# Forward pass of a mixed-attention transformer with routed experts and conditioned layers

A Trainium2 kernel in Tile, and a series of changes to it. Each change is traced through the code, then its result is given.

The kernel keeps the 256-token activations feature-major in SBUF and runs one mixer, a cross-attention, a routed expert block and two conditioned layers. The function `wtile` brings a weight block in by a DMA from the sync queue, splits it into a high and a low F32R part on ScalarE and VectorE, and `mm3` adds three products per chunk in PSUM. Side work (`ada_tiles`, `mem_kv`, `ctx_chain`) is written as Python generators, and `fill` places a chosen number of their steps between the main steps. Tiles of one tag share the pool's slots and are first written in code order; a slot is handed on when all accesses to its tile are done, and semaphores between the engines follow from the recorded reads and writes.

## The inputs

The reference program's inputs, by name, type and shape:

~~~text
x: float32 [1, 256, 1024]
mem: float32 [1, 256, 1024]
norm_mix: float32 [1, 1024]
w_in: float32 [1, 1024, 3080]
b_forget: float32 [1, 8]
norm_fox_out: float32 [1, 512]
norm_sb_out: float32 [1, 512]
w_out: float32 [1, 1024, 1024]
norm_xattn: float32 [1, 1024]
norm_mem: float32 [1, 1024]
w_xq: float32 [1, 1024, 1024]
w_xkv: float32 [1, 1024, 2048]
w_xo: float32 [1, 1024, 1024]
norm_ffn: float32 [1, 1024]
w_router_group: float32 [1, 1024, 4]
b_router_group: float32 [1, 4]
w_router_expert: float32 [1, 1024, 16]
b_router_expert: float32 [1, 16]
w_exp_gate: float32 [1, 16, 1024, 256]
w_exp_up: float32 [1, 16, 1024, 256]
w_exp_down: float32 [1, 16, 256, 1024]
norm_final: float32 [1024]
c_2: float32 [1, 1024]
ctx_2: float32 [1, 256, 1024]
c_ctx_2: float32 [1024]
norm1_g_2: float32 [2, 1024]
norm2_g_2: float32 [2, 1024]
w_ada_2: float32 [2, 1024, 6144]
b_ada_2: float32 [2, 6144]
w_in_2: float32 [2, 1024, 2560]
w_out_2: float32 [2, 1024, 1024]
attn_sink_2: float32 [2, 4]
conv_w_2: float32 [2, 31, 1, 256]
conv_b_2: float32 [2, 256]
conv_ln_g_2: float32 [2, 256]
conv_ln_b_2: float32 [2, 256]
diff_lq1_2: float32 [2, 32]
diff_lk1_2: float32 [2, 32]
diff_lq2_2: float32 [2, 32]
diff_lk2_2: float32 [2, 32]
diff_subln_g_2: float32 [2, 64]
na_rpb_2: float32 [2, 4, 15, 31]
w_gate_2: float32 [2, 1024, 2816]
w_up_2: float32 [2, 1024, 2816]
w_down_2: float32 [2, 2816, 1024]
final_g_2: float32 [1024]
~~~

## The kernel

This version passes the check below. Parts that the changes do not touch are left out, as marked.

~~~python
import math
import numpy as np
import concourse.bass as bass
import concourse.tile as tile
from concourse import mybir
F32 = mybir.dt.float32
F32R = mybir.dt.float32r
BF = mybir.dt.bfloat16
I32 = mybir.dt.int32
AF = mybir.ActivationFunctionType
ALU = mybir.AluOpType
AX = mybir.AxisListType
PS = bass.MemoryType.PSUM
P = 128
D = 1024
T = 256
KC = 8
NEG = -1e30
EPS = 1e-6
FF = 2816
NF = FF // P
LATE = 1500
PSW = dict(reuse_waits="tile")
FSPLIT = (((0, 8), (8, 8), (16, 6)), ((0, 12), (12, 10)))
_CONST = ["ident", "ntri", "tri", "perm_a", "perm_c", "blk64"]
def _constants():
# ... lines 27 to 31 left out
    def perm(dim):
        h = dim // 2
        m = np.zeros((P, P), np.float32)
        for o in range(P):
            b, r = divmod(o, dim)
            if r < h:
                m[b * dim + r + h, o] = -1.0
            else:
                m[b * dim + r - h, o] = 1.0
        return m
# ... lines 42 to 52 left out
    dmask = np.tile(dm, (2, 4))
    def rope(dim):
        t = np.arange(T)
        row = (t // 64).astype(np.float32)
        col = (t % 64).astype(np.float32)
        nf = dim // 4
        inv = (10000.0 ** (-np.arange(nf, dtype=np.float32) / nf)).astype(np.float32)
        ang = np.concatenate([row[:, None] * inv, col[:, None] * inv], axis=-1)
        cs_, sn_ = np.cos(ang), np.sin(ang)
        idx = np.arange(P) % (dim // 2)
        return cs_.T[idx].astype(np.float32), sn_.T[idx].astype(np.float32)
# ... lines 64 to 71 left out
NBASE = P * len(_CONST) + 134
NCONST = NBASE + 4 * T
NMASK = 3 * P + T
def _pack(w, cw):
    k, n = w.shape
    kc = k // P
    a = w.reshape(kc, P, n // cw, cw).transpose(2, 1, 0, 3)
    return np.ascontiguousarray(a).reshape(n // cw, P, kc * cw)
def _fm(v):
    return np.ascontiguousarray(v.reshape(-1, P).T)
def _act(x):
    return np.ascontiguousarray(x.reshape(T, KC, P).transpose(2, 1, 0)).reshape(P, KC * T)
_SMALL = {}
def _layout(inp):
    g = {k: np.asarray(v) for k, v in inp.items()}
    out = {}
    out["x"] = _act(g["x"][0])
    out["mem"] = _act(g["mem"][0])
    out["ctx"] = _act(g["ctx_2"][0])
    out["const"] = _constants()
    cols, off = [], 0
    def put(name, a):
        nonlocal off
        a = np.ascontiguousarray(a).reshape(P, -1)
        _SMALL[name] = (off, a.shape[1])
        off += a.shape[1]
        cols.append(a)
    def rep(v):
        return np.broadcast_to(np.asarray(v).reshape(1, -1), (P, np.asarray(v).size))
# ... lines 101 to 110 left out
    for l in range(2):
# ... lines 112 to 120 left out
        put(f"subln_{l}", np.tile(g["diff_subln_g_2"][l], 2))
# ... lines 122 to 139 left out
    for l in range(2):
        out[f"w_ada_{l}"] = _pack(g["w_ada_2"][l], 256)
        out[f"w_in2_{l}"] = _pack(g["w_in_2"][l][:, pin], 256)
        out[f"w_out2_{l}"] = _pack(g["w_out_2"][l][pout], 256)
# ... lines 144 to 150 left out
class Net:
    marks = None
    def __init__(self, nc, tc, ins, out, small):
        self.nc, self.tc, self.ins, self.out, self.small_at = nc, tc, ins, out, small
        self.n_ev = 0
    cur = ""
    def mark(self, label):
        if label[:1] != "+":
            self.cur = label
        if self.marks is not None:
            self.marks.append((self.nc.next_id(), label))
    def sm(self, name, i=None, n=1):
        o, w = self.small_at[name]
        if i is None:
            return self.small[:, o:o + w]
        return self.small[:, o + i:o + i + n]
    def cst(self, name):
        i = _CONST.index(name)
        return self.const[:, i * P:(i + 1) * P]
    @staticmethod
    def kt(t, n=T):
        return t.rearrange("p (k n) -> p k n", n=n)
    def mm(self, ps, a, b, start, stop):
        self.nc.tensor.matmul(ps, a, b, start=start, stop=stop, skip_group_check=True)
    def bank(self, pool, name):
        return pool.tile([P, 512], F32, name=name)
    def act_pair(self, pool, n=KC, tag="x", w=T):
        return tuple(pool.tile([P, n, w], F32R, name=tag + s) for s in "hl")
    def evict(self, out, ps):
        self.n_ev += 1
        if self.n_ev % 2:
            self.nc.scalar.copy(out, ps)
        else:
            self.nc.vector.tensor_copy(out, ps)
    def split(self, hi, lo, src):
        self.nc.scalar.copy(hi, src)
        self.nc.vector.tensor_sub(lo, src, hi.bitcast(F32))
    def wtile(self, src, kc, cw):
        nc = self.nc
        raw = self.wraw.tile([P, 2048], F32, name="wraw")
        nc.sync.dma_start(raw[:, :kc * cw], src)
        w = []
        for k0 in range(0, kc, kc // 2):
            n = kc // 2 * cw
            r = raw[:, k0 * cw:k0 * cw + n]
            hi = self.whi.tile([P, 1024], F32R, name="whi")
            lo = self.wlo.tile([P, 1024], F32R, name="wlo")
            nc.scalar.copy(hi[:, :n], r)
            nc.vector.tensor_sub(lo[:, :n], r, hi[:, :n].bitcast(F32))
            hv, lv = self.kt(hi[:, :n], cw), self.kt(lo[:, :n], cw)
            w += [(hv[:, k], lv[:, k]) for k in range(kc // 2)]
        return w
    def mm3(self, ps, a, b, first, last):
        self.mm(ps, a[0], b[0], first, False)
        self.mm(ps, a[0], b[1], False, False)
        self.mm(ps, a[1], b[0], False, last)
    def fgemm(self, pss, w, act, shared=False):
        n = len(w)
        for k, (h, l) in enumerate(w):
            for c, ps in enumerate(pss):
                cs = slice(c * P, c * P + P)
                self.mm3(ps, (h[:, cs], l[:, cs]), (act[0][:, k], act[1][:, k]), k == 0 and not (shared and c), k == n - 1)
    def fpair(self, w, act, pool=None):
        ps = self.bank(*(pool or (self.ps_mm, "mm")))
        self.fgemm([ps[:, 0:T], ps[:, T:2 * T]], w, act, True)
        return ps
    def tpair(self, w, act):
        ps = self.bank(self.ps_mm, "mm")
        for k, wk in enumerate(w):
            for tt in range(2):
                ts = slice(tt * P, tt * P + P)
                self.mm3(ps[:, tt * T:(tt + 1) * T], (act[0][:, k, ts], act[1][:, k, ts]), wk, k == 0 and tt == 0, k == len(w) - 1)
        return ps
    def rstd(self, ps, inv):
        nc = self.nc
        a = self.st.tile([P, T], F32, name="rs_a")
        y = self.st.tile([P, T], F32, name="rs_y")
        u = self.st.tile([P, T], F32, name="rs_u")
        nc.scalar.activation(u, ps, AF.Ln, scale=inv, bias=self.eps)
        nc.scalar.activation(y, u, AF.Exp, scale=-0.5)
        nc.vector.tensor_scalar(a, ps, -0.5 * inv, -0.5 * EPS, op0=ALU.mult, op1=ALU.add)
        nc.vector.tensor_mul(u, a, y)
        nc.vector.tensor_mul(u, u, y)
        nc.vector.scalar_tensor_tensor(y, u, 1.5, y, op0=ALU.add, op1=ALU.mult)
        return y
    def sumsq(self, x, kc, lhs):
        nc = self.nc
        ps = self.bank(self.ps_t, "pt")[:, :T]
        for h in range(0, kc, 2):
            n = min(2, kc - h)
            sq = self.kt(self.sq.tile([P, 2 * T], F32, name="sq")[:, :n * T])
            nc.scalar.activation(sq, x[:, h:h + n], AF.Square)
            parts = [sq[:, i] for i in range(n)]
            if h + 2 < kc:
                red = self.sq.tile([P, T], F32, name="red")
                nc.vector.tensor_add(red, parts[0], parts[1])
                parts = [red]
            for i, p in enumerate(parts):
                self.mm(ps, lhs, p, h == 0 and i == 0, h + 2 >= kc and i == n - 1)
        return ps
    def norm(self, x, kc, gain, act, keep=None):
        nc = self.nc
        r = self.rstd(self.sumsq(x, kc, self.ones), 1.0 / (kc * P))
        for h in range(0, kc, 2):
            y = self.kt(self.yt.tile([P, 2 * T], F32, name="y"))
            for k in range(2):
                nc.vector.scalar_tensor_tensor(y[:, k], x[:, h + k], gain(h + k), r, op0=ALU.mult, op1=ALU.mult)
            if act is not None:
                self.split(act[0][:, h:h + 2], act[1][:, h:h + 2], y)
            if keep is not None:
                keep(h, y)
    def norm_mod(self, x, gs, sh, act):
        nc = self.nc
        r = self.rstd(self.sumsq(x, KC, self.ones), 1.0 / D)
        for k in range(KC):
            y = self.yt.tile([P, T], F32, name="ym")
            hi, lo = act[0][:, k], act[1][:, k]
            nc.vector.scalar_tensor_tensor(y, x[:, k], gs(k), r, op0=ALU.mult, op1=ALU.mult)
            nc.scalar.activation(hi, y, AF.Identity, bias=sh(k))
            nc.vector.scalar_tensor_tensor(lo, y, sh(k), hi.bitcast(F32), op0=ALU.add, op1=ALU.subtract)
    def norm_out(self, x, gain):
        nc = self.nc
        r = self.rstd(self.sumsq(x, KC, self.ones), 1.0 / D)
        for k in range(KC):
            nc.vector.scalar_tensor_tensor(x[:, k], x[:, k], gain(k), r, op0=ALU.mult, op1=ALU.mult)
    def soft(self, ss, nk, sink=None, scale=1.0):
        nc = self.nc
        n = len(ss)
        nm = self.tiny.tile([P, 16], F32, name="nm")
        mx, sm, r, t = (nm[:, 4 * i:4 * i + n] for i in range(4))
        ps = []
        for i, s in enumerate(ss):
# ... lines 283 to 289 left out
        for i, s in enumerate(ss):
            p = self.pp.tile([P, 512], F32, name="p")
# ... lines 292 to 297 left out
    def transp(self, out, blocks):
        n = len(blocks)
        ps = self.bank(self.ps_t, "pt")
        for j, b in enumerate(blocks):
            self.nc.tensor.transpose(ps[:, j * P:(j + 1) * P], b, self.cst("ident"))
        self.evict(out, ps[:, :n * P])
    def weigh(self, ps, r, n):
        pT = self.pt.tile([P, 2, 4, P], F32, name="pT")
# ... lines 306 to 309 left out
        if n <= 2:
            pT = pT.rearrange("p h n q -> p (h n q)")[:, 0:2 * n * P].rearrange("p (h n q) -> p h n q", h=2, n=n)
            self.transp(pT.rearrange("p h n q -> p (h n q)"), blk[0] + blk[1])
        else:
            for i in range(2):
                self.transp(pT[:, i].rearrange("p n q -> p (n q)"), blk[i])
        return pT
    def pv(self, po, qt, v, pT):
        for j in range(len(v)):
            for i in range(2):
                self.mm(po[64 * i:64 * i + 64, qt * P:qt * P + P], v[j][i], pT[:, i, j], j == 0, j == len(v) - 1)
    def run(self, stop=None):
        nc, tc = self.nc, self.tc
        from contextlib import ExitStack
        with ExitStack() as st:
            pool = lambda name, bufs, **kw: st.enter_context(tc.tile_pool(name=name, bufs=bufs, **kw))
            self.keep = pool("keep", 1)
            self.wraw, self.whi, self.wlo = pool("wraw", 3), pool("whi", 5), pool("wlo", 5)
            self.sq, self.yt, self.st = pool("sq", 2), pool("yt", 2), pool("st", 1)
            self.work = pool("work", 2)
            self.tiny = pool("tiny", 6)
            self.pp, self.pt = pool("pp", 4), pool("pt", 2)
            k = self.keep
            self.x = k.tile([P, KC, T], F32, name="x")
            self.ctx = k.tile([P, KC, T], F32, name="ctx")
            self.small = k.tile([P, self.ins["small"].shape[1]], F32, name="small")
            self.const = k.tile([P, NCONST], F32, name="const")
            self.constb = k.tile([P, P + NMASK], BF, name="constb")
            xv = self.kt(self.ins["x"])
            nc.sync.dma_start(self.x[:, 0:4], xv[:, 0:4])
            nc.sync.dma_start(self.small, self.ins["small"])
            nc.sync.dma_start(self.x[:, 4:8], xv[:, 4:8])
            nc.sync.dma_start(self.const[:, 0:NBASE], self.ins["const"][:, 0:NBASE])
            self.ones = k.tile([P, P], F32, name="ones")
            nc.vector.memset(self.ones, 1.0)
            self.eps = k.tile([P, 1], F32, name="eps")
            nc.vector.memset(self.eps, EPS)
            nc.vector.tensor_copy(self.constb[:, 0:P], self.cst("ident"))
            self.identb, self.cmask, self.lmask, self.smask = (self.constb[:, i * P:(i + 1) * P] for i in range(4))
            self.dmask = self.constb[:, 4 * P:]
            o = len(_CONST) * P
            self.four = self.const[:, o:o + 4]
            self.slots = self.const[:, o + 4:o + 68]
            self.fold = self.const[:, o + 68:o + 132]
            self.adasel = self.const[:, o + 132:o + 134]
            self.rope_t = [self.const[:, NBASE + i * T:NBASE + (i + 1) * T] for i in range(4)]
            self.ada = [[k.tile([P, KC, 2], F32, name=f"ada{l}{i}") for i in range(6)] for l in range(2)]
            self.exp_tables()
            self.ada_prep()
            self.gens = {"ada": self.ada_tiles()}
            with tc.tile_pool(name="b1", bufs=1) as self.b1:
                with ExitStack() as ps:
                    self.psum(ps, "a")
                    self.gens["mem"] = self.mem_kv()
                    self.mixer1()
                    if stop == "mix":
                        return self.finish()
                    self.gens["ctx"] = self.ctx_chain()
                    with tc.tile_pool(name="cc", bufs=1) as self.cc:
                        self.xattn()
                        if stop == "xattn":
                            return self.finish()
                        self.route()
                        self.run_all("ctx")
                self.moe()
                if stop == "moe":
                    return self.finish()
            self.psum(st, "b")
            self.norm_out(self.x, lambda c: self.sm("norm_final", c))
            self.fill("ada", 5)
            for l in range(2):
                self.layer(l, stop)
                if stop and stop.startswith(f"l{l}"):
                    return self.finish()
            self.norm_out(self.x, lambda c: self.sm("final_g", c))
            self.finish()
    def psum(self, st, tag):
        for name, n in (("mm", 2), ("s", 3), ("t", 2), ("o", 1)):
            setattr(self, "ps_" + name, st.enter_context(self.tc.tile_pool(name=f"ps_{name}_{tag}", bufs=n, space=PS, **PSW)))
    def finish(self):
        self.nc.sync.dma_start(self.kt(self.out), self.x)
    def exp_tables(self):
        self.nc.scalar.preload_act_table_set("natural_log_exp_and_others")
    def fill(self, name, n):
        g = self.gens[name]
        self.mark("+" + name)
        for _ in range(n):
            try:
                next(g)
            except StopIteration:
                break
        self.mark(self.cur)
    def run_all(self, name):
        self.fill(name, 10 ** 6)
    def mixer1(self):
        nc, tc = self.nc, self.tc
        self.mark("m1")
        with tc.tile_pool(name="m1", bufs=1) as m:
            xn = self.act_pair(m)
            wf = self.kt(self.sm("w_f"), 8)
            pf = self.bank(self.ps_s, "s")
            def gates(h, y):
                for tt in range(2):
                    for k in range(2):
                        self.mm(pf[:, tt * 8:tt * 8 + 8], y[:, k, tt * P:tt * P + P], wf[:, h + k],
                                tt == 0 and h + k == 0, h + k == KC - 1)
            self.norm(self.x, KC, lambda c: self.sm("norm_mix", c), xn, gates)
            self.fill("ada", 4)
            f = m.tile([P, 4, 16], F32, name="f")
            for tt in range(2):
                nc.vector.tensor_add(f[:, 0, tt * 8:tt * 8 + 8], pf[:, tt * 8:tt * 8 + 8], self.sm("b_forget"))
            nc.scalar.activation(f[:, 1], f[:, 0], AF.Abs)
            nc.scalar.activation(f[:, 2], f[:, 1], AF.Exp, scale=-1.0)
            nc.scalar.activation(f[:, 1], f[:, 2], AF.Ln, bias=1.0)
            nc.vector.scalar_tensor_tensor(f[:, 3], f[:, 0], 0.0, f[:, 1], op0=ALU.min, op1=ALU.subtract)
            pc = self.bank(self.ps_t, "pt")
            self.mm(pc[0:8, 0:P], f[:, 3, 0:8], self.cst("tri"), True, True)
            self.mm(pc[0:8, P:2 * P], f[:, 3, 0:8], self.ones, False, False)
            self.mm(pc[0:8, P:2 * P], f[:, 3, 8:16], self.cst("tri"), False, True)
            ncT = m.tile([8, T], F32, name="ncT")
            nc.scalar.mul(ncT, pc[0:8, 0:T], -1.0)
            masks = self.wraw.tile([P, 2048], F32, name="wraw")
            nc.sync.dma_start(masks[:, 0:NMASK], self.ins["const"][:, NCONST:])
            nc.vector.tensor_copy(self.constb[:, P:], masks[:, 0:NMASK])
            nc.sync.dma_start(self.const[:, NBASE:], self.ins["const"][:, NBASE:NCONST])
            oc = m.tile([P, KC, T], F32, name="oc")
            for side in range(2):
                self.mark("m1")
                W = lambda i: self.wtile(self.ins["w_in"][side * 6 + i], KC, 256)
                for half in range(2):
                    q, kk, v = (m.tile([P, 2, T], F32, name=nm, bufs=2 + (nm != "q")) for nm in "qkv")
                    nc.scalar.mul(q, self.kt(self.fpair(W(half), xn)), 0.125)
                    self.fill("ada", 1)
                    self.evict(kk, self.kt(self.fpair(W(2 + half), xn)))
                    self.fill("ada", 1)
                    self.evict(v, self.kt(self.tpair(W(4 + half), xn)))
                    self.fill("ada", 1)
                    (self.fox if side == 0 else self.stick)(q, kk, v, oc[:, side * 4:side * 4 + 4], ncT, half)
            self.fill("mem", 99)
            self.mark("m1out")
            mx = self.act_pair(m)
            for side in range(2):
                s = slice(side * 4, side * 4 + 4)
                self.norm(oc[:, s], 4, lambda c: self.sm("norm_out", side * 4 + c), (mx[0][:, s], mx[1][:, s]))
            self.fill("ada", 2)
            self.proj_add("w_out", mx)
    def proj_add(self, name, act):
        for t in range(4):
            ps = self.fpair(self.wtile(self.ins[name][t], KC, 256), act)
            xs = self.x[:, 2 * t:2 * t + 2]
            self.nc.vector.tensor_add(xs, xs, self.kt(ps))
    def fox(self, q, k, v, oc, ncT, half):
# ... lines 462 to 464 left out
        for c in range(2):
            po = self.bank(self.ps_o, "po")
            h = 4 * half + 2 * c
            for qt in range(2):
# ... lines 469 to 473 left out
                for i, s in enumerate(ss):
                    mm(s, self.cst("ident")[0:8, h + i:h + i + 1].to_broadcast([8, P]), ncT[:, :nk], False, False)
                    mm(s[:, nk - P:nk], self.identb, self.cmask, False, True)
                pT = self.weigh(*self.soft(ss, nk), qt + 1)
                self.pv(po, qt, [[v[:, j, c * P + b:c * P + b + 64] for b in (0, 64)] for j in range(qt + 1)], pT)
            self.evict(oc[:, 2 * half + c], po[:, 0:T])
    def stick(self, q, k, v, oc, ncT, half):
# ... lines 481 to 484 left out
        for c in range(2):
            po = self.bank(self.ps_o, "po")
            pT = self.pt.tile([P, 2, 4, P], F32, name="pT").rearrange("p h n q -> p h (n q)")
# ... lines 488 to 492 left out
            for i, z in enumerate(zs):
                mm(z[:, 0:P], self.identb, self.smask, False, False)
                mm(z[:, T:T + P], self.identb, self.smask, False, False)
                a = self.pp.tile([P, 512], F32, name="p")[:, 0:384]
                sp = self.pp.tile([P, 512], F32, name="p")[:, 0:384]
# ... lines 498 to 501 left out
                mm(z[:, 0:T], ntri, sp[:, 0:T], False, False)
                mm(z[:, P:T], ntri[:, 0:1].to_broadcast([P, P]), sp[:, T:384], False, False)
                mm(z[:, T:384], ntri, sp[:, T:384], False, True)
                nc.scalar.activation(pT[:, i, 0:384], z[:, 0:384], AF.Exp)
# ... lines 506 to 509 left out
    def mem_kv(self):
        nc = self.nc
        mem = self.b1.tile([P, KC, T], F32, name="mk")
        nc.sync.dma_start(mem, self.kt(self.ins["mem"]))
        mn = self.act_pair(self.b1, tag="f")
        self.norm(mem, KC, lambda c: self.sm("norm_mem", c), mn)
        yield
        self.mk = self.b1.tile([P, KC, T], F32, name="mk")
        self.mv = self.b1.tile([P, 2, D], F32, name="mv")
        for t in range(4):
            self.evict(self.mk[:, 2 * t:2 * t + 2], self.kt(self.fpair(self.wtile(self.ins["w_xkv"][t], KC, 256), mn)))
            yield
        for t in range(4):
            ps = self.tpair(self.wtile(self.ins["w_xkv"][4 + t], KC, 256), mn)
            self.evict(self.mv[:, :, t * T:(t + 1) * T], self.kt(ps))
            yield
    def xattn(self):
        nc, tc = self.nc, self.tc
        mm = self.mm
        self.mark("xa")
        with tc.tile_pool(name="xa", bufs=1) as m:
            xn = self.act_pair(m)
            self.norm(self.x, KC, lambda c: self.sm("norm_xattn", c), xn)
            self.fill("ctx", 2)
            q = m.tile([P, KC, T], F32, name="q")
            for t in range(4):
                self.evict(q[:, 2 * t:2 * t + 2], self.kt(self.fpair(self.wtile(self.ins["w_xq"][t], KC, 256), xn)))
            ox = self.act_pair(m)
            k, v = self.mk, self.mv
            self.mark("xatt")
            for h in range(4):
                pT = self.pt.tile([P, 2, 4, P], F32, name="pT").rearrange("p h n q -> p (h n q)")
                ss = [self.bank(self.ps_s, "s") for qt in range(2)]
                for qt, s in enumerate(ss):
                    for j in range(2):
                        mm(s[:, :T], q[:, 2 * h + j, qt * P:qt * P + P], k[:, 2 * h + j], j == 0, j == 1)
                ps, r = self.soft(ss, T, scale=0.0625)
                for qt, p in enumerate(ps):
                    nc.vector.tensor_scalar(p[:, :T], p[:, :T], r[:, qt:qt + 1], None, op0=ALU.mult)
                self.transp(pT[:, 0:512], [p[:, kc * P:kc * P + P] for kc in range(2) for p in ps])
                pT = self.kt(pT[:, 0:512])
                po = self.bank(self.ps_o, "po")
                for j in range(2):
                    for kc in range(2):
                        mm(po[:, j * T:(j + 1) * T], v[:, kc, h * T + j * P:h * T + j * P + P], pT[:, kc], j == 0 and kc == 0, kc == 1)
                s = slice(2 * h, 2 * h + 2)
                o = self.kt(self.work.tile([P, 512], F32, name="silu"))
                self.evict(o, self.kt(po))
                self.split(ox[0][:, s], ox[1][:, s], o)
            self.fill("ctx", 4)
            self.mark("xo")
            self.proj_add("w_xo", ox)
    def route(self):
# ... lines 563 to 568 left out
        self.xt = tuple(b1.tile([P, 2, D], F32R, name=nm) for nm in ("mk", "mv"))
        def use(h, y):
            for tt in range(2):
                for k in range(2):
                    mm(ps[:, tt * 20:tt * 20 + 20], y[:, k, tt * P:tt * P + P], wr[:, h + k],
                       tt == 0 and h + k == 0, h + k == KC - 1)
            pt = self.bank(self.ps_t, "pt")
            for tt in range(2):
                for k in range(2):
                    nc.tensor.transpose(pt[:, tt * T + k * P:tt * T + k * P + P], y[:, k, tt * P:tt * P + P], self.cst("ident"))
            self.split(self.xt[0][:, :, h * P:h * P + T], self.xt[1][:, :, h * P:h * P + T], self.kt(pt))
        self.norm(self.x, KC, lambda c: self.sm("norm_ffn", c), None, use)
        V = nc.vector
        r = b1.tile([P, 2, 128], F32, name="route")
# ... lines 583 to 589 left out
        def first_max(val, mx, oh, t1, t2):
            V.tensor_reduce(mx, val, axis=AX.X, op=ALU.max)
            V.tensor_tensor(t1, val, bc(mx), op=ALU.is_equal)
            V.tensor_mul(t1, t1, four)
            V.tensor_reduce(t2, t1, axis=AX.X, op=ALU.max)
            V.tensor_tensor(oh, t1, bc(t2), op=ALU.is_equal)
# ... lines 596 to 624 left out
        self.gate = b1.tile([P, 2, 16, 2], F32R, name="gate")
# ... lines 626 to 636 left out
        most = b1.tile([P, 2], F32, name="most")
        self.most = b1.tile([P, 2], I32, name="mosti")
        V.tensor_reduce(most[:, 0:1], ps[:, 32:48], axis=AX.X, op=ALU.max)
        V.tensor_copy(self.most[:, 0:1], most[:, 0:1])
    def moe(self):
        nc, tc = self.nc, self.tc
        self.mark("moe")
        with tc.tile_pool(name="moe", bufs=1) as self.mp, tc.tile_pool(name="ps_y", bufs=1, space=PS, **PSW) as self.ps_y, \
                tc.tile_pool(name="ps_r", bufs=4, space=PS, **PSW) as self.ps_r:
            self.moe_round(0)
            most = nc.values_load(self.most[0:1, 0:1], min_val=0, max_val=T)
            with tc.If(most > 64):
                self.moe_round(1)
                with tc.If(most > 128):
                    self.moe_round(2)
                    with tc.If(most > 192):
                        self.moe_round(3)
        self.exp_tables()
    def moe_round(self, r):
        nc, mp = self.nc, self.mp
        mm = self.mm
        V = nc.vector
        rot = lambda: self.bank(self.ps_r, "r")
        ident = mp.tile([P, P], F32R, name="identr")
        V.tensor_copy(ident, self.cst("ident"))
        G = mp.tile([P, 2, 16, 64], F32R, name="G")
        pos = self.pos
        if r:
            pos = mp.tile([P, 2, 16], F32, name="pos")
            V.tensor_scalar(pos, self.pos, -64.0 * r, None, op0=ALU.add)
        for tt in range(2):
            V.tensor_tensor(G[:, tt], pos[:, tt].rearrange("p (e o) -> p e o", o=1).to_broadcast([P, 16, 64]),
                            self.slots.rearrange("p (o s) -> p o s", o=1).to_broadcast([P, 16, 64]), op=ALU.is_equal)
        yps = [self.bank(self.ps_y, f"y{j}") for j in range(4)]
        gs = mp.tile([P, 16], F32, name="gs")
        def gather(g):
            pool, nms = (self.b1, ("fh", "fl")) if g % 2 == 0 else (mp, ("xg0", "xg1"))
            out = []
            for half in range(2):
                xg = pool.tile([P, 4, 512], F32R, name=nms[half])
# ... lines 677 to 686 left out
        def up(e, xg):
            e4 = e % 4
            pg = rot()
            w = self.wtile(self.ins["w_egu"][e, 0], 4, 512) + self.wtile(self.ins["w_egu"][e, 1], 4, 512)
            for k, (wh, wl) in enumerate(w):
                mm(pg, xg[k][:, e4], wh, k == 0, False)
                mm(pg, xg[k][:, e4], wl, False, k == KC - 1)
            gu = self.work.tile([P, 512], F32, name="silu")
            nc.scalar.copy(gu, pg)
            return gu
        def mid(e, gu):
            gd = mp.tile([P, 2, P], F32R, name="gd", bufs=2)
            nc.gpsimd.tensor_copy(gd.rearrange("p t (h s) -> p t h s", h=2),
                                  G[:, :, e].bitcast(F32).rearrange("p t (o s) -> p t o s", o=1).to_broadcast([P, 2, 2, 64]))
            pS = rot()
            for tt in range(2):
                mm(pS[:, tt * P:tt * P + P], gd[:, tt], ident, tt == 0, True)
                mm(pS[:, T:T + 2], gd[:, tt], self.gate[:, tt, e], False, tt == 1)
            S = mp.tile([P, T], F32R, name="S", bufs=2)
# ... lines 706 to 710 left out
            s = mp.tile([P, P], F32, name="sl", bufs=2)
            hid = mp.tile([P, 2, 2, 64], F32R, name="hid", bufs=2)
# ... lines 713 to 716 left out
        def down(e, hid):
            w = self.wtile(self.ins["w_ed"][e], 2, D)
            out = []
            for half in range(2):
# ... lines 721 to 726 left out
                oh = mp.tile([P, 512], F32R, name="oh", bufs=2)
                ol = mp.tile([P, 512], F32R, name="ol", bufs=2)
# ... lines 729 to 732 left out
        def scatter(e, S, out):
            for half, (oh, ol) in enumerate(out):
                for k in range(4):
                    y = yps[2 * half + k // 2][:, (k % 2) * T:(k % 2) * T + T]
                    mm(y, oh[:, k * P:k * P + P], S, e == 0 and k % 2 == 0, False)
                    mm(y, ol[:, k * P:k * P + P], S, False, e == 15)
# ... lines 739 to 753 left out
    def ada_prep(self):
        nc = self.nc
        c = self.sm("c")
        e = self.work.tile([P, 16], F32, name="cs_e")
        self.cs = self.keep.tile([P, KC, 32], F32, name="cs")
        nc.vector.memset(self.cs, 0.0)
        self.sigmoid(e, c)
        tv = lambda t: t.rearrange("p (k s) -> p k s", s=2)
        nc.vector.tensor_mul(self.cs[:, :, 0:2], tv(e), tv(c))
    def ada_tiles(self):
        nc = self.nc
        mm = self.mm
        for l in range(2):
            for t in range(24):
                yield
                ps = self.bank(self.ps_mm, "mm")
                row = self.work.tile([P, T], F32, name="adarow")
                raw = self.kt(self.wraw.tile([P, 2048], F32, name="wraw"))
                nc.sync.dma_start(raw, self.kt(self.ins[f"w_ada_{l}"][t]))
                for kc in range(KC):
                    g = 32 * (kc % 4)
                    mm(ps[g:g + 32, 0:T], self.cs[:, kc], raw[:, kc], kc < 4, kc >= 4)
                self.evict(row, ps[:, 0:T])
                pf = self.bank(self.ps_t, "pt")
                for j in range(2):
                    mm(pf[:, 2 * j:2 * j + 2], row[:, j * P:j * P + P], self.adasel, j == 0, True)
                c0 = 2 * t
                b = self.sm(f"b_ada_{l}", c0, 2)
                a = self.ada[l][t // 4][:, c0 % 8:c0 % 8 + 2]
                up = lambda v: v.rearrange("p (c o) -> p c o", o=1).to_broadcast([P, 2, 2])
                nc.vector.tensor_add(a, pf[:, 0:4].rearrange("p (c s) -> p c s", s=2), up(b))
                if t // 4 in (1, 4):
                    g = self.sm(f"norm{1 if t // 4 == 1 else 2}_{l}", c0 % 8, 2)
                    nc.vector.scalar_tensor_tensor(a, a, 1.0, up(g), op0=ALU.add, op1=ALU.mult)
    def ad(self, l, which, s):
        return lambda c: self.ada[l][which][:, c, s:s + 1]
    def kv_tiles(self, pool, tag):
        kv = {}
        kv["ka"] = pool.tile([P, 1, T], F32, name=tag + "ka")
        kv["va"] = pool.tile([P, 2, P], F32, name=tag + "va")
        for g in "cd":
            kv["k" + g] = pool.tile([P, 2, T], F32, name=tag + "k" + g)
            kv["v" + g] = pool.tile([P, 2, T], F32, name=tag + "v" + g)
        return kv
    def ctx_chain(self):
        self.kvc = self.kv_tiles(self.keep, "c")
        nc = self.nc
        nc.sync.dma_start(self.ctx, self.kt(self.ins["ctx"]))
        act = self.act_pair(self.b1, tag="f")
        self.norm_mod(self.ctx, self.ad(0, 1, 1), self.ad(0, 0, 1), act)
        yield
        ycat = self.cc.tile([P, KC, T], F32, name="ycat")
        yield from self.mixer2(0, self.cc, [(act, self.kvc, False, True)], [self.kvc], ycat, "+")
        mx = self.act_pair(self.b1, tag="f")
        yield from self.out2(0, ycat, mx, self.ctx, 1)
    def out2(self, l, ycat, mx, res, s):
        for k in range(0, KC, 2):
            self.split(mx[0][:, k:k + 2], mx[1][:, k:k + 2], ycat[:, k:k + 2])
        for t in range(4):
            ps = self.fpair(self.wtile(self.ins[f"w_out2_{l}"][t], KC, 256), mx)
            for c in range(2):
                o = res[:, 2 * t + c]
                self.nc.vector.scalar_tensor_tensor(o, ps[:, c * T:(c + 1) * T], self.ad(l, 2, s)(2 * t + c), o,
                                                    op0=ALU.mult, op1=ALU.add)
            yield
    def layer(self, l, stop):
        nc, tc = self.nc, self.tc
        self.mark("n1")
        with tc.tile_pool(name=f"l{l}", bufs=1) as lp:
            if l == 0:
# ... lines 824 to 826 left out
                streams = [(act, kvx, True, True)]
            else:
                act = self.act_pair(lp)
                act_c = self.act_pair(lp, tag="c")
                self.norm_mod(self.x, self.ad(l, 1, 0), self.ad(l, 0, 0), act)
                self.norm_mod(self.ctx, self.ad(l, 1, 1), self.ad(l, 0, 1), act_c)
                kvx = self.kv_tiles(lp, "x")
                self.kvc = self.kv_tiles(self.keep, "c")
                streams = [(act, kvx, True, True), (act_c, self.kvc, False, False)]
            self.fill("ada", 4)
            ycat = lp.tile([P, KC, T], F32, name="ycat")
            for _ in self.mixer2(l, lp, streams, [kvx, self.kvc], ycat, ""):
                pass
            self.fill("ada", 10)
            self.mark("wout2")
            mx = self.act_pair(lp)
# ... lines 843 to 847 left out
    def ffn(self, l):
        nc, tc = self.nc, self.tc
        self.mark("ffn")
        res = [(self.x, 0), (self.ctx, 1)][:2 - l]
        n = T * len(res)
        with tc.tile_pool(name=f"ffn{l}", bufs=1) as m:
            act = self.act_pair(m, w=n)
            for r, s in res:
                ts = slice(s * T, s * T + T)
                self.norm_mod(r, self.ad(l, 4, s), self.ad(l, 3, s), (act[0][:, :, ts], act[1][:, :, ts]))
            self.fill("ada", 4)
            for hf, (c0, nc_) in enumerate(FSPLIT[l]):
                hh, hl = self.act_pair(m, FSPLIT[l][0][1], "h", n)
                for cp in range(0, nc_, 2):
                    t = (c0 + cp) // 2
                    pg, pu = [], []
                    for ps, nm, pool, b in ((pg, "w_g", self.ps_mm, "mm"), (pu, "w_u", self.ps_s, "s")):
                        w = self.wtile(self.ins[f"{nm}_{l}"][t], KC, 256)
                        if n == T:
                            ps.append(self.fpair(w, act, (pool, b)))
                        else:
                            ps += [self.bank(pool, b) for c in range(2)]
                            self.fgemm(ps, w, act)
                    for i in range(len(pg)):
                        s = self.work.tile([P, 512], F32, name="silu")
# ... lines 873 to 877 left out
                for oc in range(8):
                    w = self.wtile(self.ins[f"w_d_{l}{hf}"][oc], nc_, P)
                    ps = self.bank(self.ps_mm, "mm")
                    self.fgemm([ps[:, :n]], w, (hh, hl))
                    for r, s in res:
                        o = r[:, oc]
                        nc.vector.scalar_tensor_tensor(o, ps[:, s * T:s * T + T], self.ad(l, 5, s)(oc), o, op0=ALU.mult, op1=ALU.add)
                if l == 0:
                    self.fill("ada", 2)
        self.exp_tables()
    def rope(self, dst, ps, scale, which):
        nc = self.nc
        nch = dst.shape[1]
        n = nch * T
        cos, sin = (t.rearrange("p (o t) -> p o t", o=1).to_broadcast([P, nch, T]) for t in self.rope_t[2 * which:2 * which + 2])
        raw = self.work.tile([P, 512], F32, name="rope")[:, :n]
        nc.scalar.mul(raw, ps[:, :n], scale)
        pr = self.bank(self.ps_t, "pt")
        self.mm(pr[:, :n], self.cst("perm_c" if which else "perm_a"), raw, True, True)
        nc.vector.tensor_mul(dst, self.kt(raw), cos)
        nc.vector.tensor_mul(self.kt(raw), self.kt(pr[:, :n]), sin)
        nc.vector.tensor_add(dst, dst, self.kt(raw))
    def mixer2(self, l, m, streams, kvs, ycat, tag):
        nc = self.nc
        mm = self.mm
        W = lambda t: self.wtile(self.ins[f"w_in2_{l}"][t], KC, 256)
# ... lines 904 to 906 left out
        def qproj(t, scale, which):
            q = m.tile([P, 2, T], F32, name=tag + "q", bufs=2)
            ps = self.fpair(W(t), act)
            if roped and which is not None:
                self.rope(q, ps, scale, which)
            else:
                nc.scalar.mul(q, self.kt(ps), scale)
            return q
        def kproj(t, g, which):
            w = W(t)
            for a, kv, rp, _ in streams:
                ps = self.fpair(w, a)
                if rp and which is not None:
                    self.rope(kv["k" + g], ps, 1.0, which)
                else:
                    self.evict(kv["k" + g], self.kt(ps))
        def vproj(t, g):
            w = W(t)
            for a, kv, _, _ in streams:
                self.evict(kv["v" + g], self.kt(self.tpair(w, a)))
        def scores(q, g, c, rows, qt, more=None):
            ss = [self.bank(self.ps_s, "s") for _ in rows]
            kc = 0 if g == "a" else c
            more = more or (lambda i: ())
            for j, kv in enumerate(kvs):
                for i, s in enumerate(ss):
                    mm(s[:, j * T:(j + 1) * T], q[rows[i], c, qt * P:qt * P + P], kv["k" + g][rows[i], kc], j == 0,
                       j == len(kvs) - 1 and not more(i))
            for i, s in enumerate(ss):
                for k, (cs, lhs, rhs) in enumerate(more(i)):
                    mm(s[:, cs], lhs, rhs, False, k == len(more(i)) - 1)
            return ss
        def values(g, c):
            c = 0 if g == "a" else c
            return [[kv["v" + g][:, j, c * P + b:c * P + b + 64] for b in (0, 64)] for kv in kvs for j in range(2)]
        heads = (slice(0, 64), slice(64, P))
        self.mark(tag + "B")
        ub = m.tile([P, 2, T + 30], F32, name=tag + "ub")
        acc = m.tile([P, 2, T], F32, name=tag + "acc")
        nc.vector.memset(ub[:, :, 0:15], 0.0)
        nc.vector.memset(ub[:, :, T + 15:T + 30], 0.0)
        e = self.work.tile([P, 512], F32, name="silu")
# ... lines 949 to 951 left out
        yield
        with self.tc.high_priority(offset=-LATE):
            for c in range(2):
                wv = lambda j: self.sm(f"conv_w_{l}", c * 31 + j)
# ... lines 956 to 960 left out
        lam = m.tile([P, 8], F32, name=tag + "lam")
        lt = self.work.tile([P, 32], F32, name="lam_t")
# ... lines 963 to 990 left out
        sink = m.tile([P, 4], F32, name=tag + "sink")
        nc.vector.tensor_scalar(sink, self.sm(f"sink_{l}"), -1.0, None, op0=ALU.mult)
        w = W(1)
        for a, kv, rp, _ in streams:
            ps = self.fpair(w, a)
            vaf = self.work.tile([P, 512], F32, name="silu")[:, :T]
            self.evict(vaf, ps[:, T:2 * T])
            if rp:
                self.rope(kv["ka"], ps, 1.0, 0)
            else:
                self.evict(kv["ka"][:, 0], ps[:, 0:T])
            self.transp(kv["va"].rearrange("p k n -> p (k n)"), [vaf[:, 0:P], vaf[:, P:T]])
# ... lines 1003 to 1025 left out
        mu = self.sq.tile([P, T], F32, name="red")
# ... lines 1027 to 1034 left out
        e = self.work.tile([P, 512], F32, name="silu")
# ... lines 1036 to 1038 left out
        for c in range(2):
            po = self.bank(self.ps_o, "po")
            if roped:
                bias = m.tile([P, 4, T], F32, name="bias")
# ... lines 1043 to 1051 left out
    def sigmoid(self, out, x):
        nc = self.nc
        nc.vector.tensor_scalar(out, x, -1.0, 40.0, op0=ALU.mult, op1=ALU.min)
        nc.scalar.activation(out, out, AF.Exp)
        nc.scalar.activation(out, out, AF.Ln, bias=1.0)
        nc.scalar.activation(out, out, AF.Exp, scale=-1.0)
def kernel(**inputs):
# ... lines 1059 to 1062 left out
    ins = {k: nc.dram_tensor(f"in_{k}", v.shape, mybir.dt.from_np(v.dtype), kind="ExternalInput").ap() for k, v in arrays.items()}
    out = nc.dram_tensor("out", (P, KC * T), F32, kind="ExternalOutput").ap()
# ... lines 1065 to 1071 left out
~~~

## The check

Each version is built for the chip and then run in the instruction-level simulator with its race detector on. The run must end, and the outputs must be finite and agree with the reference within bounds. A version can fail by a data race (a PSUM bank conflict among them), a semaphore race, a deadlock, NaN or inf, wrong values, a read of memory that it has not written, or a refusal by the build. The simulator fills memory that was never written with NaN and refuses most reads of bytes that still belong to an earlier tile. Tile gives a tile its slot at its first write; tiles of one tag take their slots in the order in which the code first writes them, while other ready work may be reordered; a deadlock over slots is found when the kernel is built.

## Change 1, to the kernel above

~~~diff
--- before.py
+++ after.py
@@ -437,7 +437,7 @@
                 self.mark("m1")
                 W = lambda i: self.wtile(self.ins["w_in"][side * 6 + i], KC, 256)
                 for half in range(2):
-                    q, kk, v = (m.tile([P, 2, T], F32, name=nm, bufs=2 + (nm != "q")) for nm in "qkv")
+                    q, kk, v = (m.tile([P, 2, T], F32, name=nm, bufs=2) for nm in "qkv")
                     nc.scalar.mul(q, self.kt(self.fpair(W(half), xn)), 0.125)
                     self.fill("ada", 1)
                     self.evict(kk, self.kt(self.fpair(W(2 + half), xn)))
~~~

The kk and v tiles of mixer1 drop from three slots per tag to two, the number q already has. Two things are to be checked: whether each slot of tags k and v is released by reads in fox or stick that do not depend on the tile next written there, and whether every read of a kk or v tile comes before that slot's next first write.

The generator line makes one kk and one v tile in each trip of `for half in range(2)` under `for side in range(2)`. That is four tiles per tag, of 2 KiB per partition each. With two slots, trip three (side 1, half 0) takes trip one's slot and trip four takes trip two's. The readers are in `(self.fox if side == 0 else self.stick)(q, kk, v, ...)`, which is handed the tiles of its own trip, a slice of `oc`, and `ncT`. Any other slot it needs is given in code order, so its holder is earlier code. Trip one's release therefore needs nothing that trip three writes.

The first writes are `self.evict(kk, ...)` and `self.evict(v, ...)`. In trip three both stand after the complete calls of trips one and two, whose return value is dropped and whose names are rebound. Every read thus precedes the slot's next first write in code order, and the release holds that evict back until the reads are done. The `self.fill("ada", 1)` steps between them take no tile from pool `m1`. No circle can form.

Verdict: it passes the check.

Result: the version passed the check.

## Change 2, on top of change 1

This one passes the check and is taken as given; some later changes start from it.

~~~diff
--- before.py
+++ after.py
@@ -187,12 +187,11 @@
         self.nc.vector.tensor_sub(lo, src, hi.bitcast(F32))
     def wtile(self, src, kc, cw):
         nc = self.nc
-        raw = self.wraw.tile([P, 2048], F32, name="wraw")
-        nc.sync.dma_start(raw[:, :kc * cw], src)
         w = []
-        for k0 in range(0, kc, kc // 2):
-            n = kc // 2 * cw
-            r = raw[:, k0 * cw:k0 * cw + n]
+        n = kc // 2 * cw
+        for i in range(2):
+            r = self.wraw.tile([P, 1024], F32, name="wraw")[:, :n]
+            nc.sync.dma_start(r, src[:, i * n:i * n + n])
             hi = self.whi.tile([P, 1024], F32R, name="whi")
             lo = self.wlo.tile([P, 1024], F32R, name="wlo")
             nc.scalar.copy(hi[:, :n], r)
@@ -324,7 +323,7 @@
         with ExitStack() as st:
             pool = lambda name, bufs, **kw: st.enter_context(tc.tile_pool(name=name, bufs=bufs, **kw))
             self.keep = pool("keep", 1)
-            self.wraw, self.whi, self.wlo = pool("wraw", 3), pool("whi", 5), pool("wlo", 5)
+            self.wraw, self.whi, self.wlo = pool("wraw", 7), pool("whi", 4), pool("wlo", 4)
             self.sq, self.yt, self.st = pool("sq", 2), pool("yt", 2), pool("st", 1)
             self.work = pool("work", 2)
             self.tiny = pool("tiny", 6)
@@ -333,7 +332,7 @@
             self.x = k.tile([P, KC, T], F32, name="x")
             self.ctx = k.tile([P, KC, T], F32, name="ctx")
             self.small = k.tile([P, self.ins["small"].shape[1]], F32, name="small")
-            self.const = k.tile([P, NCONST], F32, name="const")
+            self.const = k.tile([P, NBASE], F32, name="const")
             self.constb = k.tile([P, P + NMASK], BF, name="constb")
             xv = self.kt(self.ins["x"])
             nc.sync.dma_start(self.x[:, 0:4], xv[:, 0:4])
@@ -352,29 +351,31 @@
             self.slots = self.const[:, o + 4:o + 68]
             self.fold = self.const[:, o + 68:o + 132]
             self.adasel = self.const[:, o + 132:o + 134]
-            self.rope_t = [self.const[:, NBASE + i * T:NBASE + (i + 1) * T] for i in range(4)]
             self.ada = [[k.tile([P, KC, 2], F32, name=f"ada{l}{i}") for i in range(6)] for l in range(2)]
             self.exp_tables()
             self.ada_prep()
             self.gens = {"ada": self.ada_tiles()}
             with tc.tile_pool(name="b1", bufs=1) as self.b1:
                 with ExitStack() as ps:
+                    self.cc = ps.enter_context(tc.tile_pool(name="cc", bufs=1))
                     self.psum(ps, "a")
                     self.gens["mem"] = self.mem_kv()
+                    self.gens["ctx"] = self.ctx_chain()
                     self.mixer1()
                     if stop == "mix":
                         return self.finish()
-                    self.gens["ctx"] = self.ctx_chain()
-                    with tc.tile_pool(name="cc", bufs=1) as self.cc:
-                        self.xattn()
-                        if stop == "xattn":
-                            return self.finish()
-                        self.route()
-                        self.run_all("ctx")
+                    self.xattn()
+                    if stop == "xattn":
+                        return self.finish()
+                    self.route()
+                    self.run_all("ctx")
                 self.moe()
                 if stop == "moe":
                     return self.finish()
             self.psum(st, "b")
+            self.rp = pool("rope", 1)
+            self.rope_t = self.rp.tile([P, 4, T], F32, name="rope_t")
+            nc.sync.dma_start(self.rope_t, self.kt(self.ins["const"][:, NBASE:NCONST]))
             self.norm_out(self.x, lambda c: self.sm("norm_final", c))
             self.fill("ada", 5)
             for l in range(2):
@@ -428,10 +429,9 @@
             self.mm(pc[0:8, P:2 * P], f[:, 3, 8:16], self.cst("tri"), False, True)
             ncT = m.tile([8, T], F32, name="ncT")
             nc.scalar.mul(ncT, pc[0:8, 0:T], -1.0)
-            masks = self.wraw.tile([P, 2048], F32, name="wraw")
+            masks = self.wraw.tile([P, 1024], F32, name="wraw")
             nc.sync.dma_start(masks[:, 0:NMASK], self.ins["const"][:, NCONST:])
             nc.vector.tensor_copy(self.constb[:, P:], masks[:, 0:NMASK])
-            nc.sync.dma_start(self.const[:, NBASE:], self.ins["const"][:, NBASE:NCONST])
             oc = m.tile([P, KC, T], F32, name="oc")
             for side in range(2):
                 self.mark("m1")
@@ -444,8 +444,9 @@
                     self.fill("ada", 1)
                     self.evict(v, self.kt(self.tpair(W(4 + half), xn)))
                     self.fill("ada", 1)
+                    self.fill(*(("ctx", 3) if side else ("mem", 5)))
                     (self.fox if side == 0 else self.stick)(q, kk, v, oc[:, side * 4:side * 4 + 4], ncT, half)
-            self.fill("mem", 99)
+            self.fill("ctx", 2)
             self.mark("m1out")
             mx = self.act_pair(m)
             for side in range(2):
@@ -767,12 +768,12 @@
             for t in range(24):
                 yield
                 ps = self.bank(self.ps_mm, "mm")
-                row = self.work.tile([P, T], F32, name="adarow")
-                raw = self.kt(self.wraw.tile([P, 2048], F32, name="wraw"))
-                nc.sync.dma_start(raw, self.kt(self.ins[f"w_ada_{l}"][t]))
-                for kc in range(KC):
-                    g = 32 * (kc % 4)
-                    mm(ps[g:g + 32, 0:T], self.cs[:, kc], raw[:, kc], kc < 4, kc >= 4)
+                row = self.work.tile([P, T], F32, name="adarow", bufs=1)
+                for h in range(2):
+                    raw = self.kt(self.wraw.tile([P, 1024], F32, name="wraw"))
+                    nc.sync.dma_start(raw, self.kt(self.ins[f"w_ada_{l}"][t])[:, 4 * h:4 * h + 4])
+                    for g in range(4):
+                        mm(ps[32 * g:32 * g + 32, 0:T], self.cs[:, 4 * h + g], raw[:, g], h == 0, h == 1)
                 self.evict(row, ps[:, 0:T])
                 pf = self.bank(self.ps_t, "pt")
                 for j in range(2):
@@ -889,8 +890,8 @@
         nc = self.nc
         nch = dst.shape[1]
         n = nch * T
-        cos, sin = (t.rearrange("p (o t) -> p o t", o=1).to_broadcast([P, nch, T]) for t in self.rope_t[2 * which:2 * which + 2])
-        raw = self.work.tile([P, 512], F32, name="rope")[:, :n]
+        cos, sin = (self.rope_t[:, i:i + 1].to_broadcast([P, nch, T]) for i in (2 * which, 2 * which + 1))
+        raw = self.rp.tile([P, 512], F32, name="rope", bufs=2)[:, :n]
         nc.scalar.mul(raw, ps[:, :n], scale)
         pr = self.bank(self.ps_t, "pt")
         self.mm(pr[:, :n], self.cst("perm_c" if which else "perm_a"), raw, True, True)
~~~

## Change 3, on top of change 2

~~~diff
--- before.py
+++ after.py
@@ -444,9 +444,8 @@
                     self.fill("ada", 1)
                     self.evict(v, self.kt(self.tpair(W(4 + half), xn)))
                     self.fill("ada", 1)
-                    self.fill(*(("ctx", 3) if side else ("mem", 5)))
                     (self.fox if side == 0 else self.stick)(q, kk, v, oc[:, side * 4:side * 4 + 4], ncT, half)
-            self.fill("ctx", 2)
+            self.fill("mem", 99)
             self.mark("m1out")
             mx = self.act_pair(m)
             for side in range(2):
~~~

The fills of mem and ctx before each fox or stick call are removed, and mem_kv is drained after the loop instead. Two things are to be checked: whether mem_kv writes all of self.mk and self.mv and finishes with fh and fl before ctx_chain starts, and whether the remaining ctx fills complete self.ctx and self.kvc before the cc pool closes.

`self.fill("mem", 99)` steps `mem_kv` until StopIteration, the tenth step. Its loops evict chunks 2t and 2t+1 of `self.mk` for t = 0 to 3, which is all 8, and columns t·256 to t·256+255 of `self.mv`, which is all 1024. The `mem` tile shares tag mk, but the norm in the first step reads it last, before `self.mk` is written. The ninth step's `tpair` is mem_kv's last read of fh and fl. The body of `ctx_chain` first executes at `self.fill("ctx", 2)` in `xattn`, after `mixer1` has returned, so its first writes of fh and fl follow those reads.

`xattn` gives ctx two and then four steps. After `self.route()`, `self.run_all("ctx")` allows 10 ** 6 more, which runs it to StopIteration. By then `mixer2` has filled `self.kvc` and the four blocks of `out2` have updated all 8 chunks of `self.ctx`. The cc pool belongs to the ExitStack `ps`, whose block contains `run_all`, so it closes afterwards. Both results lie in pool `keep` and outlive it.

Verdict: it passes the check.

Result: the version passed the check.

## Change 4, to the kernel above

~~~diff
--- before.py
+++ after.py
@@ -431,7 +431,6 @@
             masks = self.wraw.tile([P, 2048], F32, name="wraw")
             nc.sync.dma_start(masks[:, 0:NMASK], self.ins["const"][:, NCONST:])
             nc.vector.tensor_copy(self.constb[:, P:], masks[:, 0:NMASK])
-            nc.sync.dma_start(self.const[:, NBASE:], self.ins["const"][:, NBASE:NCONST])
             oc = m.tile([P, KC, T], F32, name="oc")
             for side in range(2):
                 self.mark("m1")
~~~

The DMA that loads the columns of self.const from NBASE up to NCONST is removed from mixer1. Two things are to be checked: whether constb still receives its mask columns before fox and stick read them, and whether every column of self.const that rope reads through rope_t is written by some other instruction first.

`masks` is a wraw tile that a DMA fills with NMASK = 3·128 + 256 = 640 columns, and `nc.vector.tensor_copy(self.constb[:, P:], masks[:, 0:NMASK])` copies them on. Both lines stay, ahead of the side loop that calls fox and stick. `cmask` and `smask` are columns 128–255 and 384–511 of `constb`, so the mask reads there find written data.

`self.const` has NCONST = 902 + 4·256 = 1926 columns. The DMA in `run` writes columns 0 to NBASE − 1 = 901; the deleted line was the one that wrote 902 to 1925. `rope_t` still consists of four 256-column views starting at NBASE. Layer 0 passes the stream `(act, kvx, True, True)`, so `if rp:` in `mixer2` calls `self.rope(kv["ka"], ps, 1.0, 0)`. With which = 0, `cos` is columns 902–1157 and `sin` is 1158–1413.

`nc.vector.tensor_mul(dst, self.kt(raw), cos)` then reads columns of `self.const` that were never filled. This harms a chip too: the rotation tables are not in SBUF, so the keys would be multiplied by leftover bytes.

Verdict: it reads memory that it has not written, or goes out of bounds.

Result: the version read memory that it had not written, or went out of bounds.

~~~text
RuntimeError: Attempt to read data for sbuf tensor const_91 (id: 9) accessed memory that's uninitialized
~~~

## Change 5, on top of change 2

~~~diff
--- before.py
+++ after.py
@@ -323,7 +323,7 @@
         with ExitStack() as st:
             pool = lambda name, bufs, **kw: st.enter_context(tc.tile_pool(name=name, bufs=bufs, **kw))
             self.keep = pool("keep", 1)
-            self.wraw, self.whi, self.wlo = pool("wraw", 7), pool("whi", 4), pool("wlo", 4)
+            self.wraw, self.whi, self.wlo = pool("wraw", 3), pool("whi", 5), pool("wlo", 5)
             self.sq, self.yt, self.st = pool("sq", 2), pool("yt", 2), pool("st", 1)
             self.work = pool("work", 2)
             self.tiny = pool("tiny", 6)
@@ -332,7 +332,7 @@
             self.x = k.tile([P, KC, T], F32, name="x")
             self.ctx = k.tile([P, KC, T], F32, name="ctx")
             self.small = k.tile([P, self.ins["small"].shape[1]], F32, name="small")
-            self.const = k.tile([P, NBASE], F32, name="const")
+            self.const = k.tile([P, NCONST], F32, name="const")
             self.constb = k.tile([P, P + NMASK], BF, name="constb")
             xv = self.kt(self.ins["x"])
             nc.sync.dma_start(self.x[:, 0:4], xv[:, 0:4])
~~~

The wraw pool goes from seven slots to three, whi and wlo go from four to five, and self.const is widened to NCONST columns. Two things are to be checked: whether no instruction reads the columns of self.const from NBASE on, which no DMA loads, and whether three wraw slots are released in time for the half tiles of wtile and ada_tiles.

The views of `self.const` have fixed ends. `cst` reaches column 6·128 = 768, and `four`, `slots`, `fold` and `adasel` run from 768 to o + 134 = 902, which is NBASE. The DMA in `run` writes 0 to 901, all of those. In the version it starts from the tile is 902 columns wide, so a later column exists there for no instruction, and the diff adds no access. The function `rope` takes cosine and sine from `self.rp.tile([P, 4, T], F32, name="rope_t")`, loaded by its own DMA before the layers. The 1024 new columns stay unwritten and unread.

In `wtile`, each half tile is read by `nc.scalar.copy` and `nc.vector.tensor_sub` in the trip that loads it. In `ada_tiles`, four matmuls read each half before the next DMA line, and `masks` is copied out one line after its load. So in code order one wraw tile is live at a time. The tile three places later waits only on earlier code, and three slots suffice. For whi and wlo, `up` holds four tiles of each, and there are now five slots.

Verdict: it passes the check.

Result: the version passed the check.

## Change 6, to the kernel above

~~~diff
--- before.py
+++ after.py
@@ -187,12 +187,11 @@
         self.nc.vector.tensor_sub(lo, src, hi.bitcast(F32))
     def wtile(self, src, kc, cw):
         nc = self.nc
-        raw = self.wraw.tile([P, 2048], F32, name="wraw")
-        nc.sync.dma_start(raw[:, :kc * cw], src)
         w = []
-        for k0 in range(0, kc, kc // 2):
-            n = kc // 2 * cw
-            r = raw[:, k0 * cw:k0 * cw + n]
+        n = kc // 2 * cw
+        for i in range(2):
+            r = self.wraw.tile([P, 1024], F32, name="wraw")[:, :n]
+            nc.sync.dma_start(r, src[:, i * n:i * n + n])
             hi = self.whi.tile([P, 1024], F32R, name="whi")
             lo = self.wlo.tile([P, 1024], F32R, name="wlo")
             nc.scalar.copy(hi[:, :n], r)
~~~

wtile now loads each weight block as two wraw tiles of 1024 columns with a DMA each, while other wraw users keep 2048 columns. Two things are to be checked: whether the three wraw slots serve both tile sizes and are released without a cyclic wait, and whether each src slice covers the columns that its hi and lo views expect for every kc and cw.

Tag wraw now carries [P, 1024] tiles from `wtile` and [P, 2048] tiles from `ada_tiles` and `masks`. Slots of a tag take the size of its largest tile, so each of the three is 8 KiB per partition and holds either. A half tile is written in columns 0 to n − 1 and read in exactly those by `nc.scalar.copy` and `nc.vector.tensor_sub` of the same trip. The ada tile is read by its eight matmuls and `masks` by the copy on the next line. Each tile's readers precede the next wraw DMA in the code, so a waiting DMA depends only on earlier instructions and no circle closes.

The former DMA matched `src` to `raw[:, :kc * cw]`, so src has kc·cw columns, which `kt` cuts into chunks of cw; the old halves began at k0 * cw, which is 0 and n. Half i takes columns i·n to i·n + n − 1 with n = kc // 2 * cw, which are chunks i·kc/2 onward. The pairs (8, 256), (4, 512) and (2, 1024) give n = 1024. `w_d` with kc = 8, 6, 12, 10 and cw = 128 gives 512, 384, 768, 640. Every kc is even and no n exceeds 1024, so `hv` and `lv` see the same chunks in the same order.

Verdict: it passes the check.

Result: the version passed the check.
